# A change to a kernel

A Trainium2 kernel in Tile. Each change is traced through the code before it is run; then its result is given, and at the end why.

## The inputs

From the reference program:

~~~python
D_MODEL = 1024
BATCH = 1
SEQ = 1024
DEPTH = 1
CTX_LEN = 256
GRID_W = 64
RET_HEADS = 4
RET_DK = 128
RET_DV = 128
RET_QK = RET_HEADS * RET_DK
RET_V = RET_HEADS * RET_DV
DIFF_HEADS = 4
DIFF_HD = 64
DIFF_DV = 2 * DIFF_HD
DIFF_QK = DIFF_HEADS * 2 * DIFF_HD
DIFF_V = DIFF_HEADS * DIFF_DV
MIX_WIDTH = RET_V + DIFF_V
IN_COLS = 2 * RET_QK + 2 * RET_V + 2 * DIFF_QK + DIFF_V
D_FF = 2816
CONV_WIDTH = 3
CHUNK = 128
Q_BLOCK = 128
ROPE_BASE = 10000.0
EPS = 1e-6
GN_EPS = 1e-5
N_MOD = 6
kernel_name = "hybrid_retention_diffattn_dit_layer"
_drawn_inputs = setup_inputs
def setup_inputs(seed: int = 0) -> dict:
    key = jax.random.key(seed)
    ks = jax.random.split(key, 20)
    f32 = jnp.float32
    D = D_MODEL
    a = 5.0 + jnp.arange(RET_HEADS, dtype=f32)
    base_logit = jnp.log(2.0 ** a - 1.0)
    return {
        "x": jax.random.normal(ks[0], (BATCH, SEQ, D), f32),
        "c": jax.random.normal(ks[1], (BATCH, D), f32),
        "ctx": jax.random.normal(ks[2], (BATCH, CTX_LEN, D), f32),
        "c_ctx": jax.random.normal(ks[3], (D,), f32),
        "w_mod": jax.random.normal(ks[4], (DEPTH, D, N_MOD * D), f32) * (0.5 * D ** -0.5),
        "b_mod": jax.random.normal(ks[5], (DEPTH, N_MOD * D), f32) * 0.02,
        "norm1_g": 1.0 + 0.02 * jax.random.normal(ks[6], (DEPTH, D), f32),
        "w_in": jax.random.normal(ks[7], (DEPTH, D, IN_COLS), f32) * D ** -0.5,
        "ret_decay_logit": base_logit[None, None, :] + 0.1 * jax.random.normal(ks[8], (DEPTH, 2, RET_HEADS), f32),
        "ret_gn_g": 1.0 + 0.02 * jax.random.normal(ks[9], (DEPTH, 2, RET_V), f32),
        "diff_lambda": 0.1 * jax.random.normal(ks[10], (DEPTH, 4, DIFF_HD), f32),
        "diff_subln_g": 1.0 + 0.02 * jax.random.normal(ks[11], (DEPTH, DIFF_V), f32),
        "w_out": jax.random.normal(ks[12], (DEPTH, MIX_WIDTH, D), f32) * MIX_WIDTH ** -0.5,
        "norm2_g": 1.0 + 0.02 * jax.random.normal(ks[13], (DEPTH, D), f32),
        "w_up": jax.random.normal(ks[14], (DEPTH, D, 2 * D_FF), f32) * D ** -0.5,
        "conv_w": jax.random.normal(ks[15], (DEPTH, CONV_WIDTH, 2 * D_FF), f32) * CONV_WIDTH ** -0.5,
        "conv_b": 0.02 * jax.random.normal(ks[16], (DEPTH, 2 * D_FF), f32),
        "w_down": jax.random.normal(ks[17], (DEPTH, D_FF, D), f32) * D_FF ** -0.5,
        "final_g": 1.0 + 0.02 * jax.random.normal(ks[18], (D,), f32),
    }
def setup_inputs(seed=0):
    import zlib
    import numpy as np
    out = dict(_drawn_inputs(seed))
    spreads = {}
    factors = {'norm1_g': 6.214,
     'ret_gn_g': 8.0,
     'diff_lambda': 5.072,
     'diff_subln_g': 8.0,
     'norm2_g': 8.0,
     'conv_b': 8.0,
     'final_g': 2.903}
    for name, (base, spread) in spreads.items():
        noise = np.random.default_rng([zlib.crc32(name.encode()), seed]).standard_normal(out[name].shape)
        drawn = base * np.exp(spread * noise) if base else spread * noise
        out[name] = __import__('jax').numpy.asarray(drawn.astype(out[name].dtype))
    for name, factor in factors.items():
        out[name] = (out[name] * factor).astype(out[name].dtype)
    return out
~~~

## The kernel

This version passes the check below. Parts that the changes do not touch are left out, as marked.

~~~python
import itertools
from contextlib import ExitStack, nullcontext
import concourse.bass as bass
import concourse.tile as tile
from concourse import mybir
from concourse._compat import with_exitstack
F32 = mybir.dt.float32
F32R = mybir.dt.float32r
BF16 = mybir.dt.bfloat16
AF = mybir.ActivationFunctionType
ALU = mybir.AluOpType
AX = mybir.AxisListType
PSUM = bass.MemoryType.PSUM
DRAM = bass.MemoryType.DRAM
P = 128
D = 1024
KD = D // P
L = 1024
NT = L // P
LC = 256
NTC = LC // P
LK = LC + L
NKT = LK // P
H = 4
DFF = 2816
NF = DFF // P
EPS = 1e-6
GN_EPS = 1e-5
LAMBDA_INIT = 0.2
RET_SCALE = 128.0 ** -0.5
DIFF_SCALE = 64.0 ** -0.5
COL_C = 0
COL_BMOD = 16
COL_N1 = 64
COL_N2 = 72
COL_SUB = 80
COL_CW = 84
COL_CB = COL_CW + 132
NCOLS = COL_CB + 44
SQP = float(P) ** 0.5
K_ID = 0
K_REL = K_ID + P
K_Q = K_REL + 2 * H * P
K_M = K_Q + 2 * H * P
K_K = K_M + 2 * P
NCONST = K_K + 2 * H
R_BMOD = 0
R_GN = 6144
R_FG = R_GN + 1024
R_DEC = R_FG + 1024
R_LAM = R_DEC + 8
TAIL = 3
EARLY = ("S1", "M1", "S0", "M0", "E1", "E0", "R", "C")
# ... lines 54 to 59 stand in the diff
@with_exitstack
def kernel_body(
    ctx: ExitStack,
    tc: tile.TileContext,
    x: bass.AP,
    ctxt: bass.AP,
    cols: bass.AP,
    rows: bass.AP,
    consts: bass.AP,
    rope: bass.AP,
    w_mod: bass.AP,
    w_mod2: bass.AP,
    w_in: bass.AP,
    w_out: bass.AP,
    w_up: bass.AP,
    w_down: bass.AP,
    out: bass.AP,
):
    nc = tc.nc
    mm = nc.tensor.matmul
    kp = ctx.enter_context(tc.tile_pool(name="kp", bufs=1))
    edge = ctx.enter_context(tc.tile_pool(name="edge", bufs=1, side="right"))
    dr = ctx.enter_context(tc.tile_pool(name="dr", bufs=1, space=DRAM))
    cl = kp.tile([P, NCOLS], F32, name="cl")
    nc.sync.dma_start(out=cl, in_=cols)
    def pad(pool, n):
        nc.vector.memset(pool.tile([P, n // 4], F32, name="pad", bufs=1), 0.0)
    pad(kp, 96)
    pad(edge, 224)
    ident = kp.tile([P, P], F32, name="ident")
    mhalf = kp.tile([P, 32], F32, name="mhalf")
    nc.vector.memset(mhalf, -0.5)
    ones = kp.tile([P, P], F32, name="ones")
    nc.vector.memset(ones, 1.0)
    def rsqrt(out_ap, in_ap, mul, eps, n):
        nc.vector.tensor_scalar(out=out_ap, in0=in_ap, scalar1=mul, scalar2=eps, op0=ALU.mult, op1=ALU.add)
        nc.gpsimd.tensor_tensor(out=out_ap, in0=out_ap, in1=mhalf[:, :n], op=ALU.pow)
    def order_only(ins, before):
        tc.add_manual_dep(ins, before.name, mybir.DependencyInfo(mybir.DependencyClass.NoSync, mybir.DependencyReason.DATA), reason="order")
    def in_order(start):
        last = {}
        for ins in nc.cur_bb.bb.instructions[start:]:
            if ins.engine not in FORCE:
                continue
            if ins.engine in last:
                order_only(ins, last[ins.engine])
            last[ins.engine] = ins
    def passes(ps, lt, rt, first, last, more=False):
        lh, ll = lt
        rh, rl = rt
        mm(ps, lh, rh, start=first, stop=False, skip_group_check=more)
        mm(ps, lh, rl, start=False, stop=False, skip_group_check=more)
        return mm(ps, ll, rh, start=False, stop=last, skip_group_check=more)
    rk_d = [dr.tile([P, L], F32, name=f"rk{h}") for h in range(H)]
    kvg_d = [dr.tile([P, H, 3, 2, P], F32, name=f"kvg{g}") for g in range(NKT // 2)]
    g1_d = dr.tile([P, D], F32, name="g1d")
    g2_d = dr.tile([P, D], F32, name="g2d")
    dq_d = [dr.tile([64, 2, 2, L], F32, name=f"dq{h}") for h in range(H)]
    dk_d = [dr.tile([64, 2, 2, LK], F32, name=f"dk{h}") for h in range(H)]
    dv_d = dr.tile([LK, 512], F32, name="dvd")
    x1_d = [dr.tile([P, D], F32, name=f"x1d{t}") for t in range(NT)]
    M = NF // 2
    a_d = [[dr.tile([P, 2, 512], F32, name=f"ad{i}_{m}") for m in range(M)] for i in range(3)]
    a_d.append([dr.tile([P, 2, 512], F32, name=f"ad3_{m}") for m in range((M + 1) // 2)])
    yr_d = [dr.tile([P, 2, H, 512], F32, name=f"yrd{i}") for i in range(2)]
    m2 = kp.tile([P, 2, KD], F32, name="m2")
    nlam = kp.tile([P, 1], F32, name="nlam")
    subg = kp.tile([P, H], F32, name="subg")
    aload = ctx.enter_context(ExitStack())
    with ExitStack() as p1:
        pctx = p1.enter_context(ExitStack())
        first = ExitStack()
        xr = first.enter_context(tc.tile_pool(name="xr", bufs=1, side="right"))
        hp = p1.enter_context(tc.tile_pool(name="hp", bufs=1))
        psx = p1.enter_context(ExitStack())
        pst = psx.enter_context(tc.tile_pool(name="pst1", bufs=3, space=PSUM, side="right"))
        psl = p1.enter_context(ExitStack())
        ps_a = psl.enter_context(tc.tile_pool(name="psa1", bufs=2, space=PSUM))
        psbS = psx.enter_context(ExitStack())
        ps_b = psbS.enter_context(tc.tile_pool(name="psb1", bufs=3, space=PSUM))
# ... lines 140 to 160 left out
        def stream_parts(b):
# ... lines 162 to 165 left out
            def get(k, c0, c1):
                return tuple(t[:, k % 2, c0:c1] for t in sl[k // 2])
            return get, more
        def stream_block(b):
            get, more = stream_parts(b)
            for _ in range(KD // 2):
                more()
            return get
# ... lines 174 to 193 left out
        class Pair:
# ... lines 195 to 233 left out
            def turn(self, behind=None):
                pt = tr_tile([P, 2, P], "pyt")
                for s in range(2):
                    ins = nc.tensor.transpose(pt[:, s, :], self.y[:, s, :], ident)
                    if behind is not None:
                        order_only(ins.ins, behind.ins)
# ... lines 240 to 244 left out
        states_at, last_y, turned_q, newest, newest_reads = {}, [], {}, [], []
        def states(heads):
# ... lines 247 to 263 left out
            for i, (h, d, g, cs) in enumerate(seq):
                if i % len(one) == 0:
                    states_at[h] = [rt.tile([P, NT, P], F32, name=f"S{e}") for e in range(2)]
                    last, made = [None, None], [-2, -2]
# ... lines 268 to 274 left out
                for c in cs:
                    made[d] += 1
                    k = made[d] if made[d] >= 0 else NT - 1
# ... lines 278 to 354 left out
        def rotated(pt, dst, rtab, blk, scale, col0, h, hf, eng=nc.vector):
# ... lines 356 to 365 left out
            newest_reads[:] = reads
# ... lines 367 to 382 left out
        def transposed(wget, dst, rtab, blk, scale, col0, order, nat=False, eng=nc.vector):
            todo = None
            for h, hf in order:
# ... lines 386 to 437 left out
        with ExitStack() as p0:
# ... lines 439 to 519 left out
            begin = len(nc.cur_bb.bb.instructions)
# ... lines 521 to 568 left out
            for k in range(KD):
# ... lines 570 to 626 left out
                if k == 5:
                    first.close()
# ... lines 629 to 759 left out
        n_units = NT * H
        units = {}
        class Unit:
# ... lines 763 to 782 left out
                nc.vector.scalar_tensor_tensor(out=self.r, in0=self.r, scalar=self.s[:, 0:1], in1=nlam, op0=ALU.mult, op1=ALU.mult)
            def combine(self):
                nc.vector.scalar_tensor_tensor(out=self.p[0], in0=self.p[1], scalar=self.r, in1=self.p[0], op0=ALU.mult, op1=ALU.add)
            def turn(self, g):
                self.pt[g] = psa.tile([P, 4, P], F32, name="pt", tag="s", bufs=2)
                for i in range(min(4, NKT - 4 * g)):
                    nc.tensor.transpose(self.pt[g][:, i, :], self.p[0][:, (4 * g + i) * P : (4 * g + i + 1) * P], ident)
            def turned(self, g):
                if self.aT is None:
                    self.aT = at.tile([P, NKT, P], F32, name="aT")
                n = min(4, NKT - 4 * g)
                nc.scalar.copy(self.aT[:, 4 * g : 4 * g + n, :], self.pt[g][:, :n, :])
            def values(self, g):
                if g == 0:
                    self.pv = psa.tile([P, P], F32, name="pv", tag="s", bufs=2)
                for c in range(4 * g, min(4 * g + 4, NKT)):
                    mm(self.pv, self.aT[:, c, :], self.v[:, c, :], start=(c == 0), stop=(c == NKT - 1))
            def out(self):
                self.o = at.tile([P, P], F32, name="oa")
                nc.scalar.copy(self.o, self.pv)
            def square(self):
                self.ss = at.tile([P, 1], F32, name="ssa")
                jk = at.tile([P, P], BF16, name="jka")
                nc.scalar.activation(jk, self.o, AF.Square, accum_out=self.ss)
                self.e = at.tile([P, 1], F32, name="e")
                nc.gpsimd.tensor_tensor(out=self.e, in0=self.s[:, 0:1], in1=self.s[:, 0:1], op=ALU.mult)
            def rstd(self):
                nc.vector.scalar_tensor_tensor(out=self.ss, in0=self.e, scalar=EPS * P, in1=self.ss, op0=ALU.mult, op1=ALU.add)
                self.pool_ins = nc.gpsimd.tensor_tensor(out=self.ss, in0=self.ss, in1=mhalf[:, :1], op=ALU.pow)
            def norm(self):
                nc.scalar.activation(self.o, self.o, AF.Copy, scale=self.ss)
            def final(self):
                self.hi, self.lo = (yT[a][self.qt // 4][:, H + self.h, self.qt % 4 * P : (self.qt % 4 + 1) * P] for a in range(2))
                self.py = psa.tile([P, P], F32, name="pty", tag="s", bufs=2)
                nc.tensor.transpose(self.py, self.o, ident)
            def high(self):
                nc.scalar.activation(self.hi, self.py, AF.Copy, scale=self.gain)
            def low(self):
                nc.vector.scalar_tensor_tensor(out=self.lo, in0=self.py, scalar=self.gain, in1=r32(self.hi), op0=ALU.mult, op1=ALU.subtract)
            def run(self, op):
                f, *g = op
                getattr(self, OPS[f])(*(int(x) for x in g))
        cur = {}
        def load(i):
            h, qt = divmod(i, NT)
            eng, ms = nc.gpsimd, ((1, 2), (0, 1)) if i == 0 else ((0, 2),)
            if qt % 4 == 0:
                cur["q"] = alq.tile([P, 2, 2, 4 * P], F32R, name="qhl")
            if qt == 0:
                cur["k"] = alk.tile([P, 2, LK], F32R, name="ks")
            for m0, m1 in ms:
                for a in range(2):
                    if qt % 4 == 0:
                        eng.dma_start(out=cur["q"][a * 64 : (a + 1) * 64, m0:m1], in_=dq_d[h][:, m0:m1, :, qt * P : (qt + 4) * P])
                for a in range(2):
                    if qt == 0:
                        eng.dma_start(out=cur["k"][a * 64 : (a + 1) * 64, m0:m1], in_=dk_d[h].rearrange("p m a l -> p a m l")[:, a, m0:m1])
            if qt == 0:
                cur["v"] = alv.tile([P, NKT, P], F32, name="va")
                last_va[:] = [eng.dma_start(out=cur["v"], in_=dv_d[:, h * P : (h + 1) * P].rearrange("(c p) e -> p c e", p=P))]
            return dict(cur)
        warm = al.tile([P, 64], F32, name="warm", bufs=1)
        nc.scalar.activation(warm[:, 0:1], nlam, AF.Exp)
        fore, last_va, made = [], [], {}
        for i in range(3):
            with tc.issue_after(last_y[0].ins):
                fore.append(load(i))
        def early():
            for _ in range(15):
                yield
            for u in range(2):
                units[u] = Unit(u)
                vars(units[u]).update(fore[u])
            for u, op in FIRST:
                at = len(nc.cur_bb.bb.instructions)
                units[u].run(op)
                made[u, op] = nc.cur_bb.bb.instructions[at:]
            order_only(made[0, "R"][0], made[1, "M0"][0])
        beside(early(), 1.0)
        transposed(wg, dq_d, rtab, 32, -DIFF_SCALE, 0, by_head[-TAIL:], eng=nc.gpsimd)
# ... lines 863 to 870 stand in the diff
    ctx_y = ctx.enter_context(ExitStack())
    ypb = ctx_y.enter_context(tc.tile_pool(name="ypb", bufs=1))
    yT = [[p.tile([P, KD, 512], F32R, name=f"yT{a}{i}") for i, p in enumerate((ypa, ypb))] for a in range(2)]
    ctx_wo = ctx.enter_context(ExitStack())
    wo = ctx_wo.enter_context(tc.tile_pool(name="wo", bufs=1))
    g1 = wo.tile([P, D], F32, name="g1")
    def out_weights(n, sl, eng=nc.sync, low=nc.vector, lag=0):
        raws = []
        for k in range(KD + lag):
            if k < KD:
                raw = wo.tile([P, 512], F32, name="woraw", bufs=4)
                eng.dma_start(out=raw, in_=w_out[n][:, k, :])
                raws.append(raw)
            yield
            if k >= lag:
                whi = wo.tile([P, 512], F32R, name="wohi", bufs=9)
                wlo = wo.tile([P, 512], F32R, name="wolo", bufs=9)
                nc.scalar.copy(whi, raws[k - lag])
                low.tensor_tensor(out=wlo, in0=raws[k - lag], in1=r32(whi), op=ALU.subtract)
                sl.append((whi, wlo))
    wo_first = []
    wo_gen = out_weights(0, wo_first, nc.gpsimd, nc.gpsimd, 2)
    with ExitStack() as p2:
        at = p2.enter_context(tc.tile_pool(name="at", bufs=2))
        psa = p2.enter_context(tc.tile_pool(name="psa", bufs=1, space=PSUM))
        psa.tile([P, 4, P], F32, name="skip", tag="s", bufs=2)
        start = len(nc.cur_bb.bb.instructions)
        order = sorted(TAU.items(), key=lambda it: it[1] % 1.0)
        for n in range(n_units + 8):
            if 1 < n < n_units:
                units[n] = Unit(n)
                vars(units[n]).update(fore[n])
            if n == 9:
                with tc.issue_after(units[n - 5].pool_ins.ins):
                    nc.gpsimd.dma_start(out=g1, in_=g1_d)
            if n in (8, 10, 12, 14):
# ... lines 907 to 916 stand in the diff
            if n + 3 < n_units:
# ... lines 918 to 923 stand in the diff
    wst = ctx_r.enter_context(tc.tile_pool(name="wst", bufs=2, side="right"))
    wop = ctx_r.enter_context(tc.tile_pool(name="wop", bufs=6, side="right"))
    psA = ctx_r.enter_context(tc.tile_pool(name="psA", bufs=4, space=PSUM))
    def split_op(src, after=None):
        hi = wop.tile([P, 4, P], F32R, name="whi")
        lo = wop.tile([P, 4, P], F32R, name="wlo")
        cast = nc.scalar.copy(hi, src)
        if after is not None:
            order_only(cast.ins, after.ins)
        nc.vector.tensor_tensor(out=lo, in0=src, in1=r32(hi), op=ALU.subtract)
        return hi, lo
    def raw_load(name, src, o=None):
        o = wst.tile([P, KD, P], F32, name=name) if o is None else o
        nc.sync.dma_start(out=o, in_=src)
        return o
    def product(ps, op, tt, first):
        hi, lo = op
        for k in range(4):
            passes(ps, (hi[:, k, :], lo[:, k, :]), (tt[0][:, k, :], tt[1][:, k, :]), first and k == 0, k == 3, not first)
            tick()
    B11, B21, B22, T1 = [tuple(yT[a][i][:, c : c + 4, :] for a in range(2)) for i, c in ((0, 0), (0, 4), (1, 0), (1, 4))]
    keptp = ctx.enter_context(ExitStack())
    x1k = keptp.enter_context(tc.tile_pool(name="x1k", bufs=1, side="right", reuse_waits="tile"))
    rawp = ExitStack()
    x1hp = rawp.enter_context(tc.tile_pool(name="x1h", bufs=1, side="right"))
    rwp = rawp.enter_context(tc.tile_pool(name="rwp", bufs=1, side="right"))
    pstS = ExitStack()
    pst = pstS.enter_context(tc.tile_pool(name="pst3", bufs=2, space=PSUM, side="right"))
    x1lS = ExitStack()
    x1lp = x1lS.enter_context(tc.tile_pool(name="x1l", bufs=1, side="right"))
    xo = x1lS.enter_context(tc.tile_pool(name="xo", bufs=1, side="right"))
    x1 = [(x1lp if t < 4 else x1hp).tile([P, D], F32, name=f"x1_{t}") for t in range(NT - 1)]
    x1.append(x1k.tile([P, D], F32, name="x1_7"))
    raw0 = rwp.tile([P, KD, 512], F32, name="raw0")
    sm2 = rwp.tile([P, 64], F32, name="sm2")
    for t in range(NT):
        nc.sync.dma_start(out=x1[t], in_=x[t * P : (t + 1) * P, :])
    def norm2(t):
        sq = xo.tile([P, D], BF16, name="sq2")
        nc.scalar.activation(sq, x1[t], AF.Square, accum_out=sm2[:, t : t + 1])
        rsqrt(sm2[:, t : t + 1], sm2[:, t : t + 1], 1.0 / D, EPS, 1)
        if t == 0:
            nc.scalar.activation(sm2[:, 32:33], sm2[:, 0:1], AF.Silu)
        for c in (0, 512):
            nc.vector.tensor_scalar(out=x1[t][:, c : c + 512], in0=x1[t][:, c : c + 512], scalar1=sm2[:, t : t + 1], scalar2=None, op0=ALU.mult)
    def turned(hf, d, raw, on_act):
        pt = pst.tile([P, 512], F32, name="pt3", tag="tr")
        for i in range(4):
            nc.tensor.transpose(pt[:, i * P : (i + 1) * P], x1[4 * hf + i][:, d * P : (d + 1) * P], ident)
        if on_act:
            nc.scalar.activation(raw, pt, AF.Identity, scale=m2[:, 1, d : d + 1], bias=m2[:, 0, d : d + 1])
        else:
            nc.vector.tensor_scalar(out=raw, in0=pt, scalar1=m2[:, 1, d : d + 1], scalar2=m2[:, 0, d : d + 1], op0=ALU.mult, op1=ALU.add)
    def split_to(src, tt, c):
        nc.scalar.copy(tt[0][:, c, :], src)
        nc.vector.tensor_tensor(out=tt[1][:, c, :], in0=src, in1=r32(tt[0][:, c, :]), op=ALU.subtract)
    def turned0():
        for d in range(KD):
            turned(0, d, raw0[:, d, :], d % 2 == 0)
            split_to(raw0[:, d, :], (B11, B21)[d // 4], d % 4)
            yield
    NPRE = 3
    NSUM = 2
    def up_load(j):
        if j == NSUM:
            b = raw_load("wrb", w_up[j + NF], x1[NT - 1].rearrange("p (k l) -> p k l", k=KD))
            return raw_load("wra", w_up[j]), b
        return raw_load("wra", w_up[j]), raw_load("wrb", w_up[j + NF])
    def sums_in_place(a, b):
        a1, a2, b1, b2 = a[:, 0:4, :], a[:, 4:8, :], b[:, 0:4, :], b[:, 4:8, :]
        nc.gpsimd.tensor_tensor(out=b1, in0=b1, in1=b2, op=ALU.add)
        nc.gpsimd.tensor_tensor(out=a1, in0=b1, in1=a1, op=ALU.subtract)
        nc.gpsimd.tensor_tensor(out=a2, in0=a2, in1=a1, op=ALU.subtract)
    with ExitStack() as p3:
        ps = p3.enter_context(tc.tile_pool(name="ps3", bufs=2, space=PSUM))
        for n in range(2):
            sl = wo_first if n == 0 else []
            for _ in wo_gen if n == 0 else out_weights(n, sl):
                pass
            for t in range(NT):
# ... lines 1004 to 1026 left out
    tpp = ctx_t.enter_context(tc.tile_pool(name="tpp", bufs=1, reuse_waits="tile"))
    cmb = ctx_t.enter_context(tc.tile_pool(name="cmb", bufs=1, reuse_waits="tile"))
    psB = ctx_r.enter_context(tc.tile_pool(name="psB", bufs=2, space=PSUM))
    T2, T3, T4 = [tuple(tpp.tile([P, 4, 512], F32R, name=f"T{i}{a}") for a in range(2)) for i in (2, 3, 4)]
    tmpS = ExitStack()
    tmpT = tmpS.enter_context(tc.tile_pool(name="tmpT", bufs=1, side="right"))
    def turned1():
# ... lines 1034 to 1049 left out
        for c in range(4):
            b11, b21 = raw0[:, c, :], raw0[:, c + 4, :]
            split_to(b11, T2, c)
# ... lines 1053 to 1056 left out
        return (next(bank_cycle) if pool is None else pool).tile([P, 512], F32, name=name, tag="bank")
# ... lines 1058 to 1075 left out
    chain, second, first, fifth, third = {}, {}, {}, {}, {}
# ... lines 1077 to 1079 left out
    for j in range(NPRE):
# ... lines 1081 to 1084 left out
        if j < 2:
            split_ahead += [split_op(ops[i][("p5", "p3")[j]]) for i in range(NSUM)]
            first[j] = first_sum(chain[j], second[j])
# ... lines 1088 to 1100 left out
    with ExitStack() as p4:
# ... lines 1102 to 1109 left out
        held, copied = {}, []
# ... lines 1111 to 1127 left out
        class Block:
# ... lines 1129 to 1133 left out
            def begin(self):
# ... lines 1135 to 1141 left out
                self.ua = first[j] if j in first else first_sum(self.chain, second[j])
                self.ub = up.tile([P, L], F32, name="ub")
            def middle(self):
                j = self.j
                product(self.chain, self.op("p6"), T2, False)
# ... lines 1147 to 1162 left out
            def gated(self, after=None):
# ... lines 1164 to 1166 left out
                if after is not None:
                    order_only(silu.ins, after.ins)
# ... lines 1169 to 1186 left out
        C = 512
# ... lines 1188 to 1192 left out
        def step(pd, a, b, first, last, more=False, ts=range(4)):
            for t in ts:
                passes(pd[t], tuple(g[:, t * P : (t + 1) * P] for g in a), b, first, last, more)
        c1 = [bank(f"c1_{t}", psB if t < 2 else psC) for t in range(4)]
        c2 = [bank(f"c2_{t}", psA) for t in range(4)]
        for m in range(2):
            pa = flat(raw_load("wra", a_d[0][m].rearrange("p c (a b) -> p (c a) b", b=P)))
            pb = wst.tile([P, KD, P], F32, name="wrb")
            for r in range(2):
                nc.sync.dma_start(out=pb[:, 4 * r : 4 * r + 4, :], in_=w_down[2 * m + r][:, :C].rearrange("p (a b) -> p a b", b=P))
            pb = flat(pb)
            for i, cc in enumerate((c1, c2)):
                step(cc, split1(pa[:, i * C : (i + 1) * C]), split1(pb[:, i * C : (i + 1) * C]), m == 0, False)
# ... lines 1206 to 1210 left out
    with ExitStack() as p5:
# ... lines 1212 to 1214 left out
        slots = itertools.cycle(("wra", "wrb"))
        def a_pair(i, m, n=2, alone=False):
# ... lines 1217 to 1219 left out
            raw = flat(raw)[:, : n * C]
            if alone:
                return [split1(raw[:, c * C : (c + 1) * C]) for c in range(n)]
            o = dop.tile([P, 2, 2 * C], F32R, name="ghl")
            nc.scalar.copy(o[:, 0, : n * C], raw)
            nc.vector.tensor_tensor(out=o[:, 1, : n * C], in0=raw, in1=r32(o[:, 0, : n * C]), op=ALU.subtract)
            return [tuple(o[:, a, c * C : (c + 1) * C] for a in range(2)) for c in range(n)]
        def less(o, a, b):
            nc.vector.tensor_tensor(out=o, in0=a, in1=b, op=ALU.subtract)
        def resident(dtype):
            return wres.tile([P, C], dtype, name="W", bufs=4 * M)
# ... lines 1231 to 1233 left out
        def load_W(m, c):
            for r in range(2):
                W[m, r, c] = resident(F32)
                nc.sync.dma_start(out=W[m, r, c], in_=w_down[2 * m + r][:, c * C : (c + 1) * C])
# ... lines 1238 to 1253 left out
        halves = [slice(0, C), slice(C, D)]
# ... lines 1255 to 1261 left out
        def old_row(t, c):
            xt = fin.tile([P, C], F32, name="x1t", bufs=4)
            nc.sync.dma_start(out=xt, in_=x1_d[t][:, halves[c]])
            return xt
        def squares(t, cols, i):
            n = cols.stop - cols.start
            jk = fin.tile([P, C], BF16, name="jk", bufs=2)
# ... lines 1269 to 1274 left out
        def gated_more(pd, r):
            tmps = [fin.tile([P, C], F32, name="more", bufs=4) for _ in range(4)]
            for t in range(4):
                nc.vector.tensor_tensor(out=tmps[t], in0=pd[t], in1=g2bc[:, C:], op=ALU.mult)
            return [(4 * r + t, tmps[t]) for t in range(4)]
        def add_more(t, tmp):
            dst = acc[t][:, C:]
# ... lines 1282 to 1314 left out
        for m in range(M):
# ... lines 1316 to 1323 left out
            if m < NT:
                t = (m + 4) % NT
                gated_row(t, halves[1], acc[t][:, C:], old_row(t, 1))
            if 2 <= m < 6:
                gated_row(m - 2, halves[0], acc[m - 2][:, :C], old_row(m - 2, 0))
# ... lines 1329 to 1333 left out
        def rows_before(m):
            if m < 4:
# ... lines 1336 to 1339 left out
                dst = acc[4 + m][:, C:]
                nc.vector.tensor_tensor(out=dst, in0=dst, in1=fg[:, C:], op=ALU.mult)
# ... lines 1342 to 1351 left out
        more = fin.tile([P, C], F32, name="more", bufs=4)
        def finish(r):
            nc.scalar.activation(acc[r][:, C:], acc[r][:, C:], AF.Copy, scale=sm4[:, r, 3:4])
            (nc.scalar if r == NT - 1 else nc.sync).dma_start(out=out[r * P : (r + 1) * P, C:], in_=acc[r][:, C:])
            scaled(r, 0, C)
        begin = len(nc.cur_bb.bb.instructions)
# ... lines 1358 to 1369 left out
        for n in range(2):
            part = slice(n * C // 2, (n + 1) * C // 2)
            for i, (a, b) in enumerate(late_ops):
                passes(c2[n][:, : C // 2], tuple(g[:, 3 * P :] for g in a), tuple(g[:, part] for g in b), i == 0, i == 3)
            gated_row(NT - 1, part, c2[n][:, : C // 2], acc[NT - 1][:, part], more[:, part])
# ... lines 1375 to 1449 left out
~~~

## The check

Each version is built for the chip and then run in the instruction-level simulator with its race detector on. The run must end, and the outputs must be finite and agree with the reference within bounds. A version can fail by a data race, a semaphore race, a deadlock, NaN or inf, wrong values, a read of memory that it has not written, or a refusal by the build. The simulator fills memory that was never written with NaN and refuses most reads of bytes that still belong to an earlier tile. Tile gives a tile its slot at its first write; tiles of one tag take their slots in the order in which the code first writes them, while other ready work may be reordered; a deadlock over slots is found when the kernel is built. The race detector takes semaphore waits and drains, with what follows from them, as order. Queue order serves between TensorE's matmuls and transposes, except in the row-tile case below; on another engine it does not order a compute instruction's write after an earlier compute instruction's read, whatever the distance. It also counts as data races, when nothing orders them, two engines on one PSUM bank and 32-partition quadrant, reads included; two matmuls from different row tiles of one tiling mode into one bank and quadrant; and two Pool instructions in which different Q7 cores both read or both write the same 16 partitions, the cores being counted from each operand's start partition. A wait on an engine's compute instruction covers its earlier compute instructions. Most reads of SBUF or PSUM bytes last written under another tensor's name are refused, padding included.

## Change 1, to the kernel above

~~~diff
--- before.py
+++ after.py
@@ -54,6 +54,7 @@
 FIRST = [(0, op) for op in EARLY[:6]] + [(1, op) for op in EARLY[:4]] + [(0, op) for op in EARLY[6:]] + [(1, op) for op in EARLY[4:]]
 OPS = dict(S="scores", M="least", E="exp", R="ratio", C="combine", T="turn", K="turned", V="values", O="out", Q="square", f="rstd", n="norm", Y="final", h="high", l="low")
 TAU = dict(S0=0.6383, M0=1.1607, E0=1.3358, S1=0.0000, M1=0.2496, E1=0.5394, R=1.5264, C=1.9075, T0=2.7282, K0=2.9894, T1=2.0034, K1=2.3845, T2=2.5020, K2=2.8031, V0=3.2166, V1=3.3979, V2=3.4379, O=3.5960, Q=3.7453, f=4.1465, n=4.3243, Y=4.9985, h=5.1177, l=5.1770)
+MOVED = {("S1", 2): [("S0", 2)], ("S0", 2): [], ("E1", 2): [("K1", 0), ("T2", 0)], ("K1", 0): [], ("T2", 0): [], ("T0", 0): [], ("K0", 0): [], ("S1", 3): [("T0", 0), ("K0", 0)]}
 FORCE = (mybir.EngineType.PE, mybir.EngineType.DVE, mybir.EngineType.Activation, mybir.EngineType.SP)
 def r32(ap):
     return ap.bitcast(F32)
@@ -863,8 +864,7 @@
         beside(iter(()), 0.0)
         for ins in newest_reads[:2]:
             order_only(ins.ins, made[1, "E0"][0])
-        order_only(newest_reads[2].ins, made[1, "M0"][0])
-        order_only(made[0, "C"][0], newest_reads[2].ins)
+        order_only(made[1, "C"][0], newest_reads[2].ins)
         psl.close()
     ctx_ya = ctx.enter_context(ExitStack())
     ypa = ctx_ya.enter_context(tc.tile_pool(name="ypa", bufs=1))
@@ -907,10 +907,14 @@
                 a, i = divmod(n // 2 - 4, 2)
                 with tc.issue_after(units[n - 5].pool_ins.ins):
                     nc.gpsimd.dma_start(out=yT[a][i][:, 0:H, :], in_=yr_d[i][:, a])
-            for op, t in order if n != 2 else sorted(order, key=lambda it: it[0] != "S1" and 1 + (it[0] != "S0")):
+            for op, t in order:
                 u = n - int(t)
-                if 0 <= u < n_units and (u > 1 or op not in EARLY):
+                if 0 <= u < n_units and (u > 1 or op not in EARLY) and MOVED.get((op, u), True):
+                    first = len(nc.cur_bb.bb.instructions)
                     units[u].run(op)
+                    made[u, op] = nc.cur_bb.bb.instructions[first:]
+                for o, v in MOVED.get((op, u), ()):
+                    units[v].run(o)
                 if op == "f" and n >= 12:
                     with tc.issue_after(units[min(n - 6, n_units - 1)].pool_ins.ins):
                         next(wo_gen, None)
@@ -918,6 +922,8 @@
                 after = units[n - 5].pool_ins if n >= 5 else last_va[0]
                 with tc.issue_after(after.ins):
                     fore.append(load(n + 3))
+        order_only(made[2, "M1"][0], made[0, "C"][0])
+        order_only(newest_reads[2].ins, made[2, "M1"][0])
         in_order(start)
     aload.close()
     ctx_r = ctx.enter_context(ExitStack())
~~~

### Trace

1. Inventory of the hunks.
 - Globals: new dict `MOVED`, keyed by (op, unit), for units 0, 2 and 3.
 - End of p1: the edges "`newest_reads[2]` behind M0(1)" and "C(0) behind `newest_reads[2]`" go, and "C(1) behind `newest_reads[2]`" comes.
 - p2 loop: the special sort for n = 2 goes, some ops are skipped or run elsewhere, and `made` is filled. The name `first` is reused. The PSUM tag `s` (2 slots), `aT` and the score and probability tiles are touched.
 - After the loop: the edges "M1(2) behind C(0)" and "`newest_reads[2]` behind M1(2)" come.

2. Order of one trip, from the fractions in `TAU`: S1, T1, h, f, M0, l, V0, M1, n, E0, K1, V1, V2, T2, R, E1, O, S0, T0, Q, K2, C, K0, Y. The integer part is the lag. Trips n = 0 and n = 1 run nothing, since units 0 and 1 have their EARLY ops done and T starts at lag 2.

3. Does every op still run exactly once? At n = 2, ("S1", 2) has a non-empty list, so S1(2) runs and then S0(2). The later ("S0", 2) gives `[]`, which is falsy, and its own follow-up loop is empty. T1(0) and M1(2) run. K1(0) and T2(0) are skipped in place and run after E1(2). T0(0) and K0(0) are skipped; K2(0) runs at its place, after T2(0). At n = 3, S1(3) runs, then T0(0) and K0(0). Unit 3 is made at the top of that trip. A missing key gives True, so all other trips stay as they were. Each op has one run.

4. Is the removed sort restored? The old key was 0 for S1, 1 for S0 and 2 for the rest, giving S1(2), S0(2), then the sorted order. `MOVED` gives the same start. Only K1, T2, T0 and K0 of unit 0 move.

5. Tag `s` has two slots, with first writes in code order. New sequence: T1(0) in slot A, T2(0) in B, T0(0) in A, T1(1) in B, V0(0) in A, T2(1) in B, T0(1) in A.
 - T0(0) needs K1(0), which precedes it in the code.
 - T1(1) needs K2(0), at n = 2.
 - V0(0) needs K0(0), run just after S1(3).
 - T2(1) needs K1(1), and T0(1) needs O(0), both earlier in n = 3.
 No release lies behind its own taker on the forced PE or Activation queue. A middle trip is unchanged: T1, V0, T2, T0, Y wait on K0, l, K1, O, K2, each earlier.

6. Is `aT` complete before `mm(self.pv, self.aT[:, c, :], ...)`? K1(0) creates the tile and writes chunks 4 to 7, K2(0) writes 8 and 9, and K0(0) writes 0 to 3. K0(0) now comes at the start of n = 3, before V0(0) at fraction .2166. All ten chunks are written under that tile, so no NaN fill is read.

7. T0(0) reads `self.p[0]` of unit 0 later than before. Could a new probability tile need that slot too soon? The tile allocations are among lines 763 to 782, left out. The ordinary schedule gives a bound: E1(u) at u + .54 comes before T0(u-2) at u + .73, so E1(2) must not need that release. The next writer, E0(2), sits at n = 3, .3358, after T0(0). C(1), needed by T1(1), belongs to the early ops.

8. Forced queues across the move. PE: S1(2), S0(2), T1(0), T2(0), S1(3), T0(0), T1(1). Activation: E1(2), K1(0), K2(0), K0(0). DVE: M1(2) is first.
 - E1(2) needs S1(2) and M1(2).
 - K1(0) needs T1(0), which is before S1(3) on PE.
 - S1(3) may wait for E1(2), which does not wait for it.
 No circle in these.

9. Direction of the manual edges: `in_order` calls `order_only(ins, last[...])`, so the first argument comes later. The new chain is C(0), M1(2), `newest_reads[2]`, C(1). The old pair placed that read between M0(1) and C(0), both DVE ops, so all four look like DVE instructions. The edges are NoSync and remove no semaphore; data waits still come from the tracked accesses.

10. Does M1(2) need `newest_reads[2]` in some way? That would be a circle at build time. Candidate: S1(2) writes PSUM that the last `rotated` read still holds. Units 0 and 1 do their scores inside p1, before `psa` exists, by the same method, so the score tiles come from a pool that is alive beside `ps_a`. `psa` shows only tag `s`, two banks, and it opens after `psl.close()`, so the takers of the freed two banks are T1(0) and T2(0). T1(0) then waits for the read, the read for M1(2), M1(2) for S1(2): PE has S1(2) ahead of T1(0). S0(2) also stands ahead of T1(0), and needs at most E0(1), an early Activation op that `newest_reads[:2]` follow. The pool line itself is left out.

11. Does the data of unit 2 come from that last read? `transposed(..., by_head[-TAIL:])` writes the tail of `dq_d`; `load(0)` takes head 0, columns 0 to 511, and unit 2 shares those tiles. `by_head` is not printed, but its name and the tail put the last item in the last head. Unit 2's loads were already placed ahead of that call in code, so their reads do not depend on its later writes. That closes it.

12. Does M1(2) or S1(2) need C(1)? In the ordinary schedule M1(u) at u + .25 comes before C(u-1) at u + .91, and DVE is forced so in the passing trips; tile counts must allow it. C(0) before M1(2) is also the ordinary order: 1.91 against 2.25. Early C(0) needs R(0) and its exponentials, none behind M1(2).

13. Names: `first` was an ExitStack closed at `k == 5`, and is rebound to `{}` later; `passes` and `product` have their own parameter. `made[2, "M1"]` is filled at n = 2; its slice's first instruction is taken in the same way as the existing M0 entry. Both edges are added before `in_order(start)`, which adds M1(2) as the first DVE entry.

14. Races: moved K1(0) and K0(0) read `pt` banks through tracked tiles, with T2(0) in the other bank. The Trainium skill's PSUM page makes two engines on one bank and quadrant a collision; Tile's waits keep same-tile pairs apart, and slot releases keep successive tenants apart.

15. Forecast: slots, data and queue orders all hold. The riskiest new access is `newest_reads[2]`, held behind M1(2) while T1(0) needs its bank; the PE order S1(2), S0(2), T1(0) closes it. What doubt remains is a hidden dependence of M1(2) on that read, a build-time deadlock.

Verdict before the run: it passes the check (chance of passing: 82 in 100).

### Result

The version passed the check.

## Why change 1 passed

A near version deadlocked:

~~~text
DeadlockException: Deadlock detected!
Tile pv_4501 (needed by I-4502, InstMatmult from kernel.py::800) is waiting for a slot of tag 's' of pool 'psa' (bufs=2); all of that tag's slots are held by pt_4490, pt_4495.
If the tiles on a line above must be live at the same time, raise bufs= for their tag or give some of them another tag.
  line 1452, in kernel: with tile.TileContext(nc) as tc:
~~~

From that version to this one:

~~~diff
--- before.py
+++ after.py
@@ -55,5 +55,5 @@
 OPS = dict(S="scores", M="least", E="exp", R="ratio", C="combine", T="turn", K="turned", V="values", O="out", Q="square", f="rstd", n="norm", Y="final", h="high", l="low")
 TAU = dict(S0=0.6383, M0=1.1607, E0=1.3358, S1=0.0000, M1=0.2496, E1=0.5394, R=1.5264, C=1.9075, T0=2.7282, K0=2.9894, T1=2.0034, K1=2.3845, T2=2.5020, K2=2.8031, V0=3.2166, V1=3.3979, V2=3.4379, O=3.5960, Q=3.7453, f=4.1465, n=4.3243, Y=4.9985, h=5.1177, l=5.1770)
-MOVED = {("S1", 2): [("S0", 2)], ("S0", 2): [], ("E1", 2): [("K1", 0), ("T2", 0)], ("K1", 0): [], ("T2", 0): [], ("T0", 0): [], ("K0", 0): [], ("S1", 3): [("T0", 0)], ("M1", 3): [("K0", 0)]}
+MOVED = {("S1", 2): [("S0", 2)], ("S0", 2): [], ("E1", 2): [("K1", 0), ("T2", 0)], ("K1", 0): [], ("T2", 0): [], ("T0", 0): [], ("K0", 0): [], ("S1", 3): [("T0", 0), ("K0", 0)]}
 FORCE = (mybir.EngineType.PE, mybir.EngineType.DVE, mybir.EngineType.Activation, mybir.EngineType.SP)
 def r32(ap):
~~~

The place that could most easily break is unit 0's last copy against its values product. Trip n = 3 runs S1(3), then `("S1", 3): [("T0", 0), ("K0", 0)]`, then T1(1), M0(2), V0(0) and M1(3) (fractions .0034, .1607, .2166, .2496). T0(0) and T1(1) fill both slots of tag `s`. V0(0) then needs T0(0)'s slot, and K0(0), the reader that frees it, already stands earlier in the code. K0(0) has also written chunks 0 to 3 of `aT`, which `values` reads.

The near version hung K0(0) on M1(3), which the code writes after V0(0). Its message has `pv_4501` waiting while `pt_4490` and `pt_4495` hold both slots; these are likely V0(0), T0(0) and T1(1). T0(0)'s slot waits for K0(0). K0(0) overwrites `aT` chunks that the earlier-written V0(0) reads, so it waits for V0(0), which waits for the slot. T1(1)'s slot is freed by K1(1), at .3845, behind K0(0) in the forced Activation order.

The deciding rule is the stated one on slots, first writes of one tag in code order, together with the message. Tile found the deadlock while building, so no program reached a chip.

The trace in hindsight. Step 5 decided it: "V0(0) needs K0(0), run just after S1(3)"; step 6 adds that all of `aT` is written first. Recounted, the step 2 order, the slot chain of step 5 and its middle trip all agree with `TAU` and `bufs=2`. Steps 7, 10 and 11 rest in part on left-out lines: the probability tiles, the score pool and `by_head`. Step 9's engine for `newest_reads[2]` is inferred. Step 15 ranks that read as the riskiest access, whereas the near version failed at K0(0) against V0(0). The pass settles that the new edges make no cycle in the build; it does not show that step 10's account of the banks is the reason.

To carry over. When copies out of a two-slot PSUM tag are moved in a software pipeline, list the tag's first writes in code order and check that the freeing reader of each slot is written before the taker, and that the copy precedes the product that reads its result.
